# A change to a kernel

A Trainium2 kernel in Tile for eight cores. Each change is traced through the code before it is run; then its result is given, and at the end why.

## The inputs

From the reference program:

~~~python
D_MODEL = 1024
BATCH = 1
SEQ = 2048
DEPTH = 1
LRU_HEADS = 16
LRU_HEAD_DIM = 64
D_LRU = LRU_HEADS * LRU_HEAD_DIM
SC_GROUPS = 8
SC_GROUP_DIM = 64
D_SC = SC_GROUPS * SC_GROUP_DIM
D_MIX = D_LRU + D_SC
D_IN = 2 * D_LRU + 3 * D_SC
LRU_CONV_WIDTH = 4
SC_CONV_WIDTH = 3
RG_C = 8.0
D_FF = 3 * D_MODEL
FFN_CONV_WIDTH = 3
EPS = 1e-6
kernel_name = "hymba_style_rglru_shortconv_convffn"
_drawn_inputs = setup_float32
def setup_float32(seed: int = 0) -> dict:
    key = jax.random.key(0)
    ks = jax.random.split(key, 20)
    f32 = jnp.float32
    res_scale = (2.0 * DEPTH) ** -0.5
    x = jax.random.normal(ks[0], (BATCH, SEQ, D_MODEL), f32)
    norm1_g = 1.0 + 0.02 * jax.random.normal(ks[1], (DEPTH, D_MODEL), f32)
    w_in = jax.random.normal(ks[2], (DEPTH, D_MODEL, D_IN), f32) * D_MODEL ** -0.5
    lru_conv_w = jax.random.normal(ks[3], (DEPTH, LRU_CONV_WIDTH, D_LRU), f32) * LRU_CONV_WIDTH ** -0.5
    lru_conv_b = 0.02 * jax.random.normal(ks[4], (DEPTH, D_LRU), f32)
    lru_wa = jax.random.normal(ks[5], (DEPTH, LRU_HEADS, LRU_HEAD_DIM, LRU_HEAD_DIM), f32) * LRU_HEAD_DIM ** -0.5
    lru_ba = 0.02 * jax.random.normal(ks[6], (DEPTH, D_LRU), f32)
    lru_wx = jax.random.normal(ks[7], (DEPTH, LRU_HEADS, LRU_HEAD_DIM, LRU_HEAD_DIM), f32) * LRU_HEAD_DIM ** -0.5
    lru_bx = 0.02 * jax.random.normal(ks[8], (DEPTH, D_LRU), f32)
    u = jax.random.uniform(ks[9], (DEPTH, D_LRU), f32, minval=0.9, maxval=0.999)
    a0 = u ** (1.0 / RG_C)
    lru_lambda = jnp.log(a0) - jnp.log1p(-a0)
    sc_conv_w = jax.random.normal(ks[10], (DEPTH, SC_CONV_WIDTH, D_SC), f32) * SC_CONV_WIDTH ** -0.5
    w_out = jax.random.normal(ks[11], (DEPTH, D_MIX, D_MODEL), f32) * D_MIX ** -0.5 * res_scale
    norm2_g = 1.0 + 0.02 * jax.random.normal(ks[12], (DEPTH, D_MODEL), f32)
    w_up = jax.random.normal(ks[13], (DEPTH, D_MODEL, 2 * D_FF), f32) * D_MODEL ** -0.5
    ffn_conv_w = jax.random.normal(ks[14], (DEPTH, FFN_CONV_WIDTH, 2 * D_FF), f32) * FFN_CONV_WIDTH ** -0.5
    w_down = jax.random.normal(ks[15], (DEPTH, D_FF, D_MODEL), f32) * D_FF ** -0.5 * res_scale
    final_g = 1.0 + 0.02 * jax.random.normal(ks[16], (D_MODEL,), f32)
    return {"x": x, "norm1_g": norm1_g, "w_in": w_in, "lru_conv_w": lru_conv_w,
            "lru_conv_b": lru_conv_b, "lru_wa": lru_wa, "lru_ba": lru_ba, "lru_wx": lru_wx,
            "lru_bx": lru_bx, "lru_lambda": lru_lambda, "sc_conv_w": sc_conv_w, "w_out": w_out,
            "norm2_g": norm2_g, "w_up": w_up, "ffn_conv_w": ffn_conv_w, "w_down": w_down,
            "final_g": final_g}
def setup_float32(seed=0):
    import zlib
    import numpy as np
    out = dict(_drawn_inputs(seed))
    spreads = {}
    factors = {'norm1_g': 3.493,
     'lru_ba': 55.859,
     'lru_bx': 57.883,
     'norm2_g': 17.363,
     'final_g': 8.176,
     'lru_conv_b': 5.713}
    for name, (base, spread) in spreads.items():
        noise = np.random.default_rng([zlib.crc32(name.encode()), seed]).standard_normal(out[name].shape)
        drawn = base * np.exp(spread * noise) if base else spread * noise
        out[name] = __import__('jax').numpy.asarray(drawn.astype(out[name].dtype))
    for name, factor in factors.items():
        out[name] = (out[name] * factor).astype(out[name].dtype)
    return out
def setup_inputs():
    return {k: jnp.asarray(v).astype(jnp.bfloat16) for k, v in setup_float32(0).items()}
~~~

## The kernel

This version passes the check below.

~~~python
import numpy as np
from contextlib import ExitStack
import concourse.bass as bass
from concourse import mybir
from concourse.masks import make_identity
from concourse.libnrt import PhysicalAddress
from concourse.replica_groups import get_dma_mask_from_physical, logical_to_physical_core_id
BF = mybir.dt.bfloat16
F32 = mybir.dt.float32
ACTF = mybir.ActivationFunctionType
OP = mybir.AluOpType
EPS = 1e-6
NB = 10
NW = 8
GS = 6
WS = 0
def input_shard_spec():
    return {"x": (None, ("core_a", "core_b", "hbm"), None)}
def kernel(tc, ins, outs):
    nc = tc.nc
    out = outs[0]
    x = ins["x"]
    groups = [list(range(8))]
    V, S, G, T = nc.vector, nc.scalar, nc.gpsimd, nc.tensor
    blk_np = np.kron(np.eye(3, dtype=np.float32), np.ones((8, 8), np.float32))
    blk_dram = nc.inline_tensor(blk_np, name="blk_tab")
    with tc.sbuf_pool(name="const", bufs=1) as cp, \
         tc.sbuf_pool(name="ring", bufs=NB) as ring, \
         tc.sbuf_pool(name="act", bufs=1) as ap_, \
         tc.psum_pool(name="ps", bufs=8) as pp:
        def ps(shape, dt=F32):
            return pp.tile(shape, dt, tag="ps", name="ps")
        eng = mybir.EngineType
        ms = ExitStack()
        ms.enter_context(tc.manual_schedule(engines={eng.PE, eng.Activation, eng.DVE, eng.Pool, eng.SP}))
        epst = cp.tile([128, 1], F32, name="epst")
        V.memset(epst[:], EPS)
        S.preload_act_table_set("natural_log_exp_and_others")
        junkw = cp.tile([128, 512], BF, name="junkw")
        V.memset(junkw[:], 0.0)
        ones = cp.tile([128, 128], BF, name="ones")
        V.memset(ones[:], 1.0)
        WG = cp.tile([128, 2, 8, 128], BF, name="WG")
        V.memset(WG[:], 0.0)
        mtab = cp.tile([128, 8], F32, name="mtab")
        V.memset(mtab[:], 1.0)
        V.memset(mtab[:, 0:1], 0.0)
        ss1 = cp.tile([128, 2, 2], F32, name="ss1")
        warm = cp.tile([128, 1], F32, name="warm")
        x0 = cp.tile([128, 1024], BF, name="x0")
        x1t = cp.tile([128, 1024], BF, name="x1t")
        xl = cp.tile([24, 128], BF, name="xl")
        idm = cp.tile([24, 24], BF, name="idm")
        evh = cp.tile([24, 8, 128], BF, name="evh")
        nc.sync.dma_start(out=x0[:], in_=x[0, 0:128, :])
        nc.sync.dma_start(out=xl[:], in_=x[0, 253:256, :].rearrange("t (d q) -> (t d) q", q=128))
        S.dma_start(out=x1t[:], in_=x[0, 128:256, :])
        p_act = nc.scalar.partition_id()
        p_dve = nc.vector.partition_id()
        def rows(a):
            return a.flatten().rearrange("(r q) -> r q", q=128)
        P0 = cp.tile([16, 128], BF, name="P0")
        P1 = cp.tile([56, 128], BF, name="P1")
        P2 = cp.tile([100, 128], BF, name="P2")
        P3 = cp.tile([72, 128], BF, name="P3")
        ident = cp.tile([128, 128], BF, name="ident")
        identf = cp.tile([128, 128], F32, name="identf")
        blk = cp.tile([24, 24], F32, name="blk")
        make_identity(nc, ident[:])
        G.dma_start(out=P0[0:8, :], in_=rows(ins["norm1_g"][:, :]))
        G.dma_start(out=P0[8:16, :], in_=rows(ins["lru_lambda"][:, :]))
        nc.sync.dma_start(out=blk[:], in_=blk_dram[:, :])
        every = ap_.tile([128, 128], F32, name="every")
        stT = ap_.tile([16, 128], F32, name="stT")
        xst = ExitStack()
        xcc = xst.enter_context(tc.collective(replica_groups=groups, shared_outs=[evh[:], every[:]], sems=2))
        inc = xcc.remote_dma_broadcast_einops(evh[:], xl[:], remote_sem=xcc.sems[1], repeat="R p f -> S p R f")
        nc.sync.dma_start(out=P1[0:32, :], in_=rows(ins["lru_conv_w"][0, :, :]))
        nc.sync.dma_start(out=P1[32:40, :], in_=rows(ins["lru_conv_b"][:, :]))
        nc.sync.dma_start(out=P1[40:48, :], in_=rows(ins["lru_ba"][:, :]))
        nc.sync.dma_start(out=P1[48:56, :], in_=rows(ins["lru_bx"][:, :]))
        make_identity(nc, identf[:])
        xcc.wait_inc(xcc.sems[1], inc, acquire=[evh[:]])
        wup_ps = ps([128, 512])
        g1 = cp.tile([128, 16], F32, name="g1")
        tpg = ps([128, 1024], BF)
        for i in range(NW):
            if i == 7:
                T.transpose(out=tpg[:, 0:16], in_=P0[:], identity=ident[0:16, 0:16])
            T.matmul(out=wup_ps[:], lhsT=ones[:], rhs=junkw[:], start=True, stop=True)
        def load_gates():
            for gi, nme in enumerate(["lru_wa", "lru_wx"]):
                wv = ins[nme][0].rearrange("(c t) i j -> t i c j", t=2)
                for t2 in range(2):
                    nc.sync.dma_start(out=WG[64 * t2:64 * t2 + 64, gi, :, 64 * t2:64 * t2 + 64], in_=wv[t2])
        fw = rows(ins["ffn_conv_w"][0, :, :])
        def chunk_in(w, c0, parts=1, between=None):
            t = ring.tile([128, 8, 512], BF, tag="w", name="w")
            src = w[0].rearrange("(k p) n -> p k n", p=128)[:, :, c0:c0 + 512]
            kk = 512 // parts
            for i in range(parts):
                nc.sync.dma_start(out=t[:, :, i * kk:(i + 1) * kk], in_=src[:, :, i * kk:(i + 1) * kk])
                if i == 0 and between:
                    between()
            return t
        def chunk_row(w, r0):
            t = ring.tile([128, 4, 1024], BF, tag="w", name="w")
            src = w[0][r0:r0 + 512, :].rearrange("(k p) n -> p k n", p=128)
            nc.sync.dma_start(out=t[:], in_=src)
            return t
        nc.sync.dma_start(out=P2[0:12, :], in_=rows(ins["sc_conv_w"][0, :, :]))
        win = {}
        for n, c0 in enumerate([0, 2560, 512, 3072, 2048, 1024, 1536]):
            win[c0] = chunk_in(ins["w_in"], c0, parts=2 if n < 3 else 1)
            if n == 0:
                load_gates()
            if n == 2:
                nc.sync.dma_start(out=P2[12:20, :], in_=rows(ins["norm2_g"][:, :]))
                nc.sync.dma_start(out=P2[20:92, :], in_=fw[0:72, :])
                nc.sync.dma_start(out=P3[:], in_=fw[72:144, :])
                nc.sync.dma_start(out=P2[92:100, :], in_=rows(ins["final_g"][:].unsqueeze(0)))
        wout = {c: chunk_row(ins["w_out"], c * 512) for c in (2, 0)}
        wup = {}
        wdn = []
        def load_up():
            wout[1] = chunk_row(ins["w_out"], 512)
            for c in range(6):
                wup[c] = chunk_in(ins["w_up"], c * 512)
                wup[c + 6] = chunk_in(ins["w_up"], 3072 + c * 512)
            wdn.extend(chunk_row(ins["w_down"], c * 512) for c in range(6))
        hT = ap_.tile([128, 8, 259], BF, name="hT")
        with tc.sbuf_pool(name="nrm", bufs=1) as np_:
            junk = np_.tile([128, 1024], BF, name="junk")
            junk2 = np_.tile([128, 1024], BF, name="junk2")
            rs1 = cp.tile([128, 2], F32, name="rs1")
            ssum = cp.tile([128, 2], F32, name="ssum")
            ssh = cp.tile([24, 1], F32, name="ssh")
            rsh = cp.tile([24, 1], F32, name="rsh")
            sp = cp.tile([128, 8], F32, name="sp")
            nat = cp.tile([128, 8], F32, name="nat")
            ch = cp.tile([128, 1, 8], F32, name="ch")
            xns = [np_.tile([128, 1024], BF, name="xn0"), np_.tile([128, 1024], BF, name="xn1")]
            xnh = np_.tile([24, 128], BF, name="xnh")
            def ssq(c):
                xx = (x0, x1t)[c]
                S.activation(out=junk[:, 0:512], in_=xx[:, 0:512], func=ACTF.Square, accum_out=ss1[:, c, 0:1])
                V.scalar_tensor_tensor(out=junk2[:, 0:512], in0=xx[:, 512:1024], scalar=1.0, in1=xx[:, 512:1024],
                                       op0=OP.mult, op1=OP.mult, accum_out=ss1[:, c, 1:2])
            def rsq(o, i, n):
                S.activation(out=o, in_=i, func=ACTF.Ln, scale=1.0 / 1024, bias=epst[0:n, :])
                S.activation(out=o, in_=o, func=ACTF.Exp, scale=-0.5)
            def ln(o, i, n):
                S.activation(out=o, in_=i, func=ACTF.Ln, scale=1.0 / 1024, bias=epst[0:n, :])
            def ex(o):
                S.activation(out=o, in_=o, func=ACTF.Exp, scale=-0.5)
            shp = ps([128, 512])
            ssq(0)
            V.tensor_add(ssum[:, 0:1], ss1[:, 0, 0:1], ss1[:, 0, 1:2])
            ssq(1)
            V.tensor_add(ssum[:, 1:2], ss1[:, 1, 0:1], ss1[:, 1, 1:2])
            V.tensor_copy(g1[:], tpg[:, 0:16])
            V.tensor_scalar(out=idm[:], in0=ident[0:24, 0:24], scalar1=mtab[0:24, bass.ds(p_dve, 1)], scalar2=None, op0=OP.mult)
            for i in range(2):
                T.matmul(out=wup_ps[:], lhsT=ones[:], rhs=junkw[:], start=True, stop=True)
            ln(rs1[:, 0:1], ssum[:, 0:1], 128)
            ex(rs1[:, 0:1])
            ln(rs1[:, 1:2], ssum[:, 1:2], 128)
            ex(rs1[:, 1:2])
            V.tensor_scalar(out=xns[0][:], in0=x0[:], scalar1=rs1[:, 0:1], scalar2=None, op0=OP.mult)
            V.tensor_scalar(out=xns[1][:], in0=x1t[:], scalar1=rs1[:, 1:2], scalar2=None, op0=OP.mult)
            slot = evh[:, bass.ds((p_act + 7) % 8, 1), :].rearrange("p r q -> p (r q)")
            S.activation(out=nat[:], in_=g1[:, 8:16], func=ACTF.Abs)
            S.activation(out=junk[0:24, 0:128], in_=slot, func=ACTF.Square, accum_out=ssh[:])
            S.activation(out=nat[:], in_=nat[:], func=ACTF.Exp, scale=-1.0)
            tps = [ps([128, 2, 512], BF) for _ in range(5)]
            where = [(0, 0), (0, 1), (1, 0), (1, 1), (2, 0), (2, 1), (3, 0), (4, 0)]
            for c in range(2):
                for d in range(8):
                    b, e = where[d]
                    T.transpose(out=tps[b][:, e, c * 128:c * 128 + 128], in_=xns[c][:, d * 128:(d + 1) * 128],
                                identity=ident[:])
                if c == 0:
                    T.matmul(out=shp[0:24, 0:1], lhsT=blk[:], rhs=ssh[:], start=True, stop=True)
            ln(rsh[:], shp[0:24, 0:1], 24)
            S.activation(out=nat[:], in_=nat[:], func=ACTF.Ln, bias=1.0)
            ex(rsh[:])
            S.activation(out=xnh[:], in_=slot, func=ACTF.Copy, scale=rsh[:])
            T.matmul(out=shp[:, 64:88], lhsT=xnh[:], rhs=idm[:], start=True, stop=True)
            for d in range(8):
                b, e = where[d]
                if d in (4, 5, 7):
                    S.activation(out=hT[:, d, 3:259], in_=tps[b][:, e, 0:256], func=ACTF.Copy, scale=g1[:, d:d + 1])
                else:
                    V.tensor_scalar(out=hT[:, d, 3:259], in0=tps[b][:, e, 0:256], scalar1=g1[:, d:d + 1], scalar2=None,
                                    op0=OP.mult)
                if d == 7:
                    S.activation(out=sp[:], in_=g1[:, 8:16], func=ACTF.Relu, scale=-1.0)
                if d == 1:
                    V.tensor_tensor(out=hT[:, :, 0:3], in0=shp[:, 64:88].rearrange("p (t d) -> p d t", d=8),
                                    in1=g1[:, 0:8].unsqueeze(2).to_broadcast([128, 8, 3]), op=OP.mult)
        V.tensor_tensor(out=sp[:], in0=sp[:], in1=nat[:], op=OP.add)
        V.tensor_scalar(out=ch[:, 0, :], in0=sp[:], scalar1=-4.0, scalar2=None, op0=OP.mult)
        par = cp.tile([128, 56], F32, name="par")
        tp = ps([128, 1024], BF)
        T.transpose(out=tp[:, 0:56], in_=P1[:], identity=ident[0:56, 0:56])
        V.tensor_copy(par[:], tp[:, 0:56])
        def lw(i, ct): return par[:, i * 8 + ct:i * 8 + ct + 1]
        def lb(ct): return par[:, 32 + ct:33 + ct]
        par2 = cp.tile([128, 172], F32, name="par2")
        def sw(i, ct): return par2[:, i * 4 + ct:1 + i * 4 + ct]
        def g2(d): return par2[:, 12 + d:13 + d]
        def FWQ(i, ft):
            q = 20 + i * 48 + ft
            return q + 8 if q >= 92 else q
        def fwc(i, ft):
            q = FWQ(i, ft)
            return par2[:, q:q + 1]
        hb = cp.tile([128, 16], F32, name="hb")
        V.tensor_scalar(out=hb[:], in0=par[:, 40:56], scalar1=0.5, scalar2=None, op0=OP.mult)
        def zmm(col, q0):
            w = win[(col // 512) * 512]
            cc = col % 512
            pt = ps([128, 512])
            n = 259 - q0
            for i, k in enumerate((0, 1, 4, 2, 3, 5, 6, 7)):
                T.matmul(out=pt[:, 0:n], lhsT=w[:, k, cc:cc + 128], rhs=hT[:, k, q0:259], start=(i == 0), stop=(i == 7))
            return pt
        y = ap_.tile([128, 12, 256], BF, name="y")
        xb1 = ap_.tile([128, 8, 256], BF, name="xb1")
        with tc.sbuf_pool(name="lru", bufs=1, reuse_waits="tile") as lp, \
                tc.sbuf_pool(name="lru2", bufs=3, reuse_waits="tile") as lp2:
            xc = lp.tile([128, 8, 256], BF, name="xc")
            av = lp.tile([128, 8, 256], F32, name="av")
            th = lp.tile([128, 8, 256], F32, name="th")
            bv = lp.tile([128, 8, 256], BF, name="bv")
            gel = lp.tile([128, 8, 256], BF, name="gel")
            sr = lp.tile([128, 8], F32, name="sr")
            st = lp.tile([128, 16], F32, name="st")
            trh = lp.tile([128, 8, 256], F32, name="trh")
            csb = lp.tile([128, 4, 258], BF, name="csb")
            tt_ = lp.tile([128, 4, 258], BF, name="tt_")
            bsb = lp.tile([128, 4, 256], BF, name="bsb")
            zp, rp, ip, tr, ti, la = {}, {}, {}, {}, {}, {}
            pq = []
            def pool_fill(n):
                for _ in range(min(n, len(pq))):
                    pq.pop(0)()
            def conv(ct, fill=()):
                fill = list(fill) + [lambda: None] * 2
                t0 = lp2.tile([128, 256], F32, name="t0")
                z = zp.pop(ct)
                S.activation(out=t0[:], in_=z[:, 3:259], func=ACTF.Identity, scale=lw(3, ct), bias=lb(ct))
                t1 = lp2.tile([128, 256], F32, name="t1")
                V.scalar_tensor_tensor(out=t1[:], in0=z[:, 2:258], scalar=lw(2, ct), in1=t0[:], op0=OP.mult, op1=OP.add)
                fill[0]()
                t2 = lp2.tile([128, 256], F32, name="t2")
                V.scalar_tensor_tensor(out=t2[:], in0=z[:, 1:257], scalar=lw(1, ct), in1=t1[:], op0=OP.mult, op1=OP.add)
                fill[1]()
                V.scalar_tensor_tensor(out=xc[:, ct, :], in0=z[:, 0:256], scalar=lw(0, ct), in1=t2[:], op0=OP.mult, op1=OP.add)
            def gates(ct):
                rp[ct] = ps([128, 512])
                T.matmul(out=rp[ct][:, 0:256], lhsT=WG[:, 0, ct, :], rhs=xc[:, ct, :], start=True, stop=True)
                ip[ct] = ps([128, 512])
                T.matmul(out=ip[ct][:, 0:256], lhsT=WG[:, 1, ct, :], rhs=xc[:, ct, :], start=True, stop=True)
                S.activation(out=trh[:, ct, :], in_=rp.pop(ct)[:, 0:256], func=ACTF.Tanh, scale=0.5, bias=hb[:, ct:ct + 1],
                             accum_out=sr[:, ct:ct + 1])
                ti[ct] = lp2.tile([128, 256], BF, name="ti")
                S.activation(out=ti[ct][:], in_=ip.pop(ct)[:, 0:256], func=ACTF.Tanh, scale=0.5, bias=hb[:, 8 + ct:9 + ct])
                la[ct] = lp2.tile([128, 256], F32, name="la")
                G.tensor_scalar(out=la[ct][:], in0=trh[:, ct, :], scalar1=1.0, scalar2=ch[:, 0, ct:ct + 1], op0=OP.add, op1=OP.mult)
                pool_fill(2)
            def decay(ct):
                S.activation(out=av[:, ct, :], in_=la[ct][:], func=ACTF.Exp)
                S.activation(out=th[:, ct, :], in_=la.pop(ct)[:], func=ACTF.Tanh, scale=-0.5)
            def drive_a(ct):
                V.scalar_tensor_tensor(out=bv[:, ct, :], in0=ti.pop(ct)[:], scalar=1.0, in1=xc[:, ct, :], op0=OP.add, op1=OP.mult)
            def drive_b(ct):
                V.scalar_tensor_tensor(out=bv[:, ct, :], in0=av[:, ct, :], scalar=1.0, in1=bv[:, ct, :], op0=OP.add, op1=OP.mult)
            cps, xps, bps, c0s = {}, {}, {}, {}
            def sc_mm(ct, which):
                if which == 0:
                    cps[ct] = zmm(2560 + ct * 128, 1)
                elif which == 1:
                    xps[ct] = zmm(3072 + ct * 128, 1)
                else:
                    bps[ct] = zmm(2048 + ct * 128, 3)
            def sc_c(ct):
                S.activation(out=csb[:, ct, :], in_=cps.pop(ct)[:, 0:258], func=ACTF.Copy)
            def sc_x(ct):
                V.tensor_tensor(out=tt_[:, ct, :], in0=xps.pop(ct)[:, 0:258], in1=csb[:, ct, :], op=OP.mult)
            def sc_conv(ct):
                c0 = lp.tile([128, 256], F32, name=f"c0_{ct}")
                c1 = lp2.tile([128, 256], F32, name="c1")
                c0s[ct] = c0
                pq.extend([
                    lambda: G.tensor_scalar(out=c0[:], in0=tt_[:, ct, 0:256], scalar1=sw(0, ct), scalar2=0.0, op0=OP.mult, op1=OP.add),
                    lambda: G.tensor_scalar(out=c1[:], in0=tt_[:, ct, 1:257], scalar1=sw(1, ct), scalar2=0.0, op0=OP.mult, op1=OP.add),
                    lambda: G.tensor_add(c0[:], c0[:], c1[:]),
                    lambda: G.tensor_scalar(out=c1[:], in0=tt_[:, ct, 2:258], scalar1=sw(2, ct), scalar2=0.0, op0=OP.mult, op1=OP.add),
                    lambda: G.tensor_add(c0[:], c0[:], c1[:]),
                ])
            def sc_y(ct):
                G.tensor_tensor(out=y[:, 8 + ct, :], in0=bsb[:, ct, :], in1=c0s.pop(ct)[:], op=OP.mult)
            def sc_b(ct):
                S.activation(out=bsb[:, ct, :], in_=bps.pop(ct)[:, 0:256], func=ACTF.Copy)
            def zl(i):
                zp[i] = zmm(i * 128, 0)
            def lag(i):
                return [lambda: drive_a(i), lambda: drive_b(i)] if i >= 0 else ()
            zl(0)
            zl(1)
            conv(0)
            S.preload_act_table_set("exp_and_others")
            zl(2)
            conv(1)
            zl(3)
            conv(2)
            gates(0)
            decay(0)
            sc_mm(0, 0)
            conv(3, lag(0))
            gates(1)
            sc_c(0)
            decay(1)
            sc_mm(1, 0)
            sc_mm(2, 0)
            zl(4)
            conv(4, lag(1))
            gates(2)
            sc_c(1)
            decay(2)
            sc_mm(3, 0)
            zl(5)
            conv(5, lag(2))
            gates(3)
            sc_c(2)
            decay(3)
            tpp = ps([128, 1024], BF)
            T.transpose(out=tpp[:, 0:100], in_=P2[:], identity=ident[0:100, 0:100])
            T.transpose(out=tpp[:, 100:172], in_=P3[:], identity=ident[0:72, 0:72])
            V.tensor_copy(par2[:], tpp[:, 0:172])
            zl(6)
            conv(6, lag(3))
            gates(4)
            sc_c(3)
            decay(4)
            zl(7)
            sc_mm(0, 1)
            sc_x(0)
            sc_conv(0)
            conv(7, lag(4))
            gates(5)
            decay(5)
            sc_mm(1, 1)
            sc_x(1)
            sc_conv(1)
            gates(6)
            decay(6)
            sc_mm(2, 1)
            sc_mm(3, 1)
            gates(7)
            decay(7)
            drive_a(5)
            s1 = lp.tile([128, 8], F32, name="s1")
            drive_a(6)
            drive_b(5)
            drive_a(7)
            V.scalar_tensor_tensor(out=s1[:], in0=sr[:], scalar=256.0, in1=ch[:, 0, :], op0=OP.add, op1=OP.mult)
            drive_b(6)
            drive_b(7)
            for ct in (2, 3):
                sc_x(ct)
                sc_conv(ct)
            S.activation(out=st[:, 0:8], in_=s1[:], func=ACTF.Exp)
            thb = lp.tile([128, 8, 256], BF, name="thb")
            for c0, c1 in ((0, 2), (2, 5), (5, 8)):
                S.activation(out=thb[:, c0:c1, :], in_=th[:, c0:c1, :], func=ACTF.Sqrt, scale=0.25)
            S.activation(out=warm[:], in_=th[:, 7, 0:1], func=ACTF.Gelu_apprx_tanh)
            for ct in range(4):
                sc_mm(ct, 2)
                sc_b(ct)
            pool_fill(99)
            for ct in range(4):
                sc_y(ct)
            def drive_c(ct):
                V.tensor_tensor(out=bv[:, ct, :], in0=bv[:, ct, :], in1=thb[:, ct, :], op=OP.mult)
            def scan1(ct):
                V.tensor_tensor_scan(out=trh[:, ct, 0:256], data0=av[:, ct, 0:256], data1=bv[:, ct, 0:256], initial=0.0,
                                     op0=OP.mult, op1=OP.add)
            drive_c(0)
            for ct in range(8):
                if ct < 7:
                    drive_c(ct + 1)
                scan1(ct)
            V.tensor_copy(st[:, 8:16].unsqueeze(2), trh[:, :, 255:256])
            def gate(ct):
                gp = zmm(1024 + ct * 128, 3)
                S.activation(out=gel[:, ct, :], in_=gp[:, 0:256], func=ACTF.Gelu_apprx_tanh)
            for ct in range(GS):
                gate(ct)
            def xtr(c):
                xx = (x0, x1t)[c]
                xp = ps([128, 8, 128], BF)
                for d in range(8):
                    T.transpose(out=xp[:, d, :], in_=xx[:, d * 128:(d + 1) * 128], identity=ident[:])
                return xp
            xp0 = xtr(0)
            stp = ps([128, 512])
            T.transpose(out=stp[0:16, 0:128], in_=st[:], identity=identf[:])
            V.tensor_copy(stT[:], stp[0:16, 0:128])
            recv = xcc.sems[0]
            inc = xcc.remote_dma_broadcast_einops(every[:].rearrange_multi_partition("(r p) f -> r p f", r=8), stT[:],
                                                  remote_sem=recv, repeat="R p f -> S R p f")
            xcc.wait_inc(recv, inc, acquire=[every[:]])
            xst.close()
            gatet = lp.tile([16, 1], F32, name="gatet")
            nc.sync.dma_start(out=gatet[:], in_=every[112:128, 0:1])
            load_up()
            xT = lp.tile([128, 8, 256], BF, name="xT")
            for ct in range(GS, 8):
                gate(ct)
            S.activation(out=xT[:, :, 0:128], in_=xp0[:], func=ACTF.Copy)
            xp1 = xtr(1)
            V.tensor_copy(xT[:, :, 128:256], xp1[:])
            wps = [ps([128, 512]) for _ in range(7)]
            def wsc(ks, ds_):
                for k in ks:
                    for d in ds_:
                        T.matmul(out=wps[d][:, 0:256], lhsT=wout[2][:, k, d * 128:(d + 1) * 128], rhs=y[:, 8 + k, :],
                                 start=(k == 0), stop=False)
            wsc(range(WS), range(7))
            evp = ps([128, 512])
            T.transpose(out=evp[:, 0:128], in_=every[:], identity=identf[:])
            AA = lp.tile([128, 8, 9], F32, name="AA")
            HH = lp.tile([128, 8, 9], F32, name="HH")
            V.memset(AA[:], 0.0)
            V.memset(HH[:], 0.0)
            ev = evp[:, 0:128].rearrange("p (r s c) -> p s c r", r=8, s=2)
            V.tensor_copy(AA[:, :, 1:9], ev[:, 0])
            V.tensor_copy(HH[:, :, 1:9], ev[:, 1])
            CC = lp.tile([128, 72], F32, name="CC")
            V.tensor_tensor_scan(out=CC[:], data0=AA[:].rearrange("p a b -> p (a b)"),
                                 data1=HH[:].rearrange("p a b -> p (a b)"), initial=0.0, op0=OP.mult, op1=OP.add)
            car = lp.tile([128, 8], F32, name="car")
            V.tensor_copy(car[:].unsqueeze(2), CC[:].rearrange("p (a b) -> p a b", b=9)[:, :, bass.ds(p_dve, 1)])
            wsc(range(WS, 4), range(7))
            wps.append(ps([128, 512]))
            wsc(range(4), [7])
            for ct in range(8):
                hs = lp2.tile([128, 256], BF, name="hs")
                V.tensor_tensor_scan(out=hs[:], data0=av[:, ct, :], data1=bv[:, ct, :], initial=car[:, ct:ct + 1],
                                     op0=OP.mult, op1=OP.add)
                V.tensor_tensor(out=y[:, ct, :], in0=hs[:], in1=gel[:, ct, :], op=OP.mult)
            for k in range(6):
                for d in range(8):
                    T.matmul(out=wps[d][:, 0:256], lhsT=wout[k // 4][:, k % 4, d * 128:(d + 1) * 128], rhs=y[:, k, :],
                             start=False, stop=False)
            for d in range(8):
                for k in (6, 7):
                    T.matmul(out=wps[d][:, 0:256], lhsT=wout[1][:, k % 4, d * 128:(d + 1) * 128], rhs=y[:, k, :],
                             start=False, stop=(k == 7))
            x1g = ap_.tile([128, 8, 256], BF, name="x1g")
            sq = ap_.tile([128, 8, 256], BF, name="sq")
            S.activation(out=warm[:], in_=epst[:], func=ACTF.Abs_reciprocal_sqrt)
            for d in range(8):
                V.tensor_tensor(out=xb1[:, d, :], in0=wps[d][:, 0:256], in1=xT[:, d, :], op=OP.add)
                S.activation(out=x1g[:, d, :], in_=xb1[:, d, :], func=ACTF.Copy, scale=g2(d))
                if d % 2 == 0:
                    G.tensor_tensor(out=sq[:, d, :], in0=xb1[:, d, :], in1=xb1[:, d, :], op=OP.mult)
                else:
                    V.tensor_tensor(out=sq[:, d, :], in0=xb1[:, d, :], in1=xb1[:, d, :], op=OP.mult)
        ms.close()
        ssp = ps([128, 512])
        for d in range(8):
            T.matmul(out=ssp[:, 0:256], lhsT=ones[:], rhs=sq[:, d, :], start=(d == 0), stop=(d == 7))
        rs2 = ap_.tile([128, 256], F32, name="rs2")
        S.activation(out=rs2[:], in_=ssp[:, 0:256], func=ACTF.Abs_reciprocal_sqrt, scale=1.0 / 1024, bias=epst[:])
        h2 = ap_.tile([128, 8, 256], BF, name="h2")
        for d in range(8):
            V.tensor_tensor(out=h2[:, d, :], in0=x1g[:, d, :], in1=rs2[:], op=OP.mult)
        with tc.sbuf_pool(name="ffn", bufs=3, reuse_waits="tile") as fp, tc.sbuf_pool(name="fin", bufs=1, reuse_waits="tile") as fin:
            gT = fin.tile([128, 24, 256], BF, name="gT")
            ub = fin.tile([128, 2, 48, 2], F32, name="ub")
            ubr = fin.tile([128, 8, 96], F32, name="ubr")
            fw3 = fin.tile([128, 3, 48], F32, name="fw3")
            for i in range(3):
                for h in range(2):
                    G.tensor_copy(fw3[:, i, 24 * h:24 * h + 24], par2[:, FWQ(i, 24 * h):FWQ(i, 24 * h) + 24])
            def upmm(col, src):
                w = wup[col // 512]
                cc_ = col % 512
                pt = ps([128, 512])
                for k in range(8):
                    T.matmul(out=pt[:, 0:256], lhsT=w[:, k, cc_:cc_ + 128], rhs=src[:, k, :], start=(k == 0), stop=(k == 7))
                return pt
            for f in range(24):
                raw = f < 2
                us = [upmm(hf * 3072 + f * 128, x1g if raw else h2) for hf in range(2)]
                if raw:
                    for hf in range(2):
                        sc_ = fp.tile([128, 512], F32, name="us")
                        V.tensor_tensor(out=sc_[:, 0:256], in0=us[hf][:, 0:256], in1=rs2[:], op=OP.mult)
                        us[hf] = sc_
                a0, a1, res = [], [], []
                for hf in range(2):
                    a0.append(fp.tile([128, 256], F32, name=f"a0_{hf}"))
                    S.activation(out=a0[hf][:, 2:256], in_=us[hf][:, 2:256], func=ACTF.Copy, scale=fwc(2, hf * 24 + f))
                    if raw:
                        S.activation(out=ub[:, 0, hf * 24 + f, :], in_=us[hf][:, 0:2], func=ACTF.Copy)
                        S.activation(out=ub[:, 1, hf * 24 + f, :], in_=us[hf][:, 254:256], func=ACTF.Copy)
                    else:
                        S.activation(out=ub[:, :, hf * 24 + f, :],
                                     in_=us[hf][:, 0:508].rearrange("p (a b) -> p a b", b=254)[:, :, 0:2], func=ACTF.Copy)
                for hf in range(2):
                    a1.append(fp.tile([128, 256], F32, name=f"a1_{hf}"))
                    V.scalar_tensor_tensor(out=a1[hf][:, 2:256], in0=us[hf][:, 1:255], scalar=fwc(1, hf * 24 + f),
                                           in1=a0[hf][:, 2:256], op0=OP.mult, op1=OP.add)
                for hf in range(2):
                    res.append(fp.tile([128, 256], BF, name=f"a2_{hf}"))
                    V.scalar_tensor_tensor(out=res[hf][:, 2:256], in0=us[hf][:, 0:254], scalar=fwc(0, hf * 24 + f),
                                           in1=a1[hf][:, 2:256], op0=OP.mult, op1=OP.add)
                gg = fp.tile([128, 256], BF, name="gg")
                S.activation(out=gg[:, 2:256], in_=res[0][:, 2:256], func=ACTF.Gelu_apprx_tanh)
                G.tensor_tensor(out=gT[:, f, 2:256], in0=gg[:, 2:256], in1=res[1][:, 2:256], op=OP.mult)
            dfg = fin.tile([128, 8, 128], BF, name="dfg")
            for d in range(8):
                G.tensor_scalar(out=dfg[:, d, :], in0=ident[:], scalar1=par2[:, 92 + d:93 + d], scalar2=0.0,
                                op0=OP.mult, op1=OP.add)
            p_sp = nc.sync.partition_id()
            pieces = [(128, 128, 4), (0, 80, 5), (80, 48, 6)]
            points = {(0, 1): {21: 1}, (1, 0): {7: 2}, (1, 1): {12: 1}, (2, 0): {6: 2}}
            NP = len(pieces)
            evs = []
            for p, (_, n, _) in enumerate(pieces):
                if p < 2:
                    evs.append([ring.tile([128, 4, 1024], BF, tag="w", name="w") for _ in range(2)])
                else:
                    evs.append([fin.tile([n, 3, 1024], BF, name=f"evn{p}"), fin.tile([n, 4, 1024], BF, name=f"evf{p}")])
            ev_aps = [e[:] for pair in evs for e in pair]
            ms.enter_context(tc.manual_schedule(engines={eng.PE, eng.Activation, eng.DVE, eng.Pool, eng.SP}))
            with tc.collective(replica_groups=groups, shared_outs=ev_aps + [ubr[:]], sems=2 * NP + 1) as cc:
                pend = []
                def flush(k=None):
                    for _ in range(len(pend) if k is None else min(k, len(pend))):
                        pend.pop(0)()
                def down(acc, f, ds_, d0, t0, n, start, stop):
                    for j, d in enumerate(ds_):
                        T.matmul(out=acc[:, (d - d0) * n:(d - d0 + 1) * n],
                                 lhsT=wdn[f // 4][:, f % 4, d * 128:(d + 1) * 128], rhs=gT[:, f, t0:t0 + n],
                                 start=start and j == 0, stop=stop and j == len(ds_) - 1)
                def finish_group(p, acc, d0, d1, st_):
                    t0, n, _ = pieces[p]
                    g = d1 - d0
                    x2, sq3, fps, ssq = st_
                    V.tensor_tensor(out=x2[:, d0:d1, :], in0=acc[:, 0:g * n].rearrange("p (a b) -> p a b", b=n),
                                    in1=xb1[:, d0:d1, t0:t0 + n], op=OP.add)
                    S.activation(out=sq3[:, d0:d1, :], in_=x2[:, d0:d1, :], func=ACTF.Square)
                    def mm():
                        for d in range(d0, d1):
                            T.matmul(out=fps[d // 4][0:n, (d % 4) * 128:(d % 4 + 1) * 128], lhsT=x2[:, d, :], rhs=dfg[:, d, :],
                                     start=True, stop=True)
                        for d in range(d0, d1):
                            T.matmul(out=ssq[0:n, 0:1], lhsT=sq3[:, d, :], rhs=ones[:, 0:1], start=(d == 0), stop=(d == 7))
                    pend.append(mm)
                def finish_piece(p, st_):
                    t0, n, _ = pieces[p]
                    x2, sq3, fps, ssq = st_
                    def fin_():
                        rs = fin.tile([n, 1], F32, name=f"rs3_{p}")
                        S.activation(out=rs[:], in_=ssq[0:n, 0:1], func=ACTF.Abs_reciprocal_sqrt, scale=1.0 / 1024,
                                     bias=epst[0:n, :])
                        fo = fin.tile([n, 1024], BF, name=f"fo{p}")
                        S.activation(out=fo[:, 0:512], in_=fps[0][0:n, :], func=ACTF.Copy, scale=rs[:])
                        V.tensor_scalar(out=fo[:, 512:1024], in0=fps[1][0:n, :], scalar1=rs[:], scalar2=None, op0=OP.mult)
                        send(p, fo)
                    pend.append(fin_)
                def send(p, fo):
                    t0, n, _ = pieces[p]
                    ev = [evs[p][0][0:n, 0:3, :], evs[p][1][0:n, 0:4, :]]
                    dst = out[0].rearrange("(r t) f -> t r f", r=8)[t0:t0 + n]
                    for arm in tc.SwitchCoreId([eng.Pool], n=128):
                        r = arm.logical % 8
                        tgt = logical_to_physical_core_id(arm.logical - r, arm.node_id_4)
                        pa = PhysicalAddress.from_phys(tgt)
                        if r == 0:
                            for h, qs in enumerate((range(1, 4), range(4, 8))):
                                total = 0
                                for q in qs:
                                    src = logical_to_physical_core_id(arm.logical + q, arm.node_id_4)
                                    total += get_dma_mask_from_physical(src, tgt).bit_count()
                                cc.wait_inc(cc.sems[2 * p + h], total, acquire=[ev[h]])
                        else:
                            cc.remote_dma(ev[r // 4][:, (r - 1) % 4 if r < 4 else r - 4, :], fo[:], remote_sem=cc.sems[2 * p + r // 4], pid=pa.pnc,
                                          routing_id=pa.rid, dma_engine_mask=get_dma_mask_from_physical(arm.pa.phys, tgt))
                    nc.sync.dma_start(out=dst[:, 0, :], in_=fo[:], cond=(p_sp == 0))
                    nc.sync.dma_start(out=dst[:, 1:4, :], in_=ev[0], cond=(p_sp == 0))
                    nc.sync.dma_start(out=dst[:, 4:8, :], in_=ev[1], cond=(p_sp == 0))
                cc.wait_entry_barrier(synchronizes=ev_aps + [ubr[:]])
                inc = cc.remote_dma_broadcast_einops(ubr[:], ub[:, 1].rearrange("p a b -> p (a b)"), remote_sem=cc.sems[2 * NP],
                                                     repeat="R p f -> S p R f")
                cc.wait_inc(cc.sems[2 * NP], inc, acquire=[ubr[:]])
                ext = fin.tile([128, 48, 4], F32, name="ext")
                rx = fin.tile([128, 48, 2], F32, name="rx")
                rt = fin.tile([128, 48, 2], F32, name="rt")
                gx = fin.tile([128, 24, 2], F32, name="gx")
                def w3(i):
                    return fw3[:, i, :].unsqueeze(2).to_broadcast([128, 48, 2])
                V.tensor_copy(ext[:, :, 2:4], ub[:, 0])
                V.tensor_tensor(out=rx[:], in0=ext[:, :, 2:4], in1=w3(2), op=OP.mult)
                V.tensor_scalar(out=ext[:, :, 0:2], in0=ubr[:, bass.ds((p_dve + 7) % 8, 1), :].rearrange("p r (a b) -> p (r a) b", b=2),
                                scalar1=mtab[:, bass.ds(p_dve, 1)], scalar2=None, op0=OP.mult)
                for i in (1, 0):
                    V.tensor_tensor(out=rt[:], in0=ext[:, :, i:i + 2], in1=w3(i), op=OP.mult)
                    V.tensor_tensor(out=rx[:], in0=rx[:], in1=rt[:], op=OP.add)
                S.activation(out=gx[:], in_=rx[:, 0:24, :], func=ACTF.Gelu_apprx_tanh)
                V.tensor_tensor(out=gT[:, :, 0:2], in0=gx[:], in1=rx[:, 24:48, :], op=OP.mult)
                S.activation(out=warm[:], in_=epst[:], func=ACTF.Abs_reciprocal_sqrt)
                for p, (t0, n, da) in enumerate(pieces):
                    accs = [ps([128, 512]) for _ in range(2)]
                    st_ = (fin.tile([128, 8, n], BF, name=f"x2_{p}"), fin.tile([128, 8, n], BF, name=f"sq3_{p}"),
                           [ps([128, 512]) for _ in range(2)], ps([128, 512]))
                    grp = [(0, da), (da, 8)]
                    split = 14 if p == 0 else 0
                    for f in range(split):
                        for a in range(2):
                            down(accs[a], f, range(*grp[a]), grp[a][0], t0, n, f == 0, False)
                    for a in range(2):
                        for f in range(split, 24):
                            down(accs[a], f, range(*grp[a]), grp[a][0], t0, n, f == 0, f == 23)
                            flush(points.get((p, a), {}).get(f, 0))
                        finish_group(p, accs[a], *grp[a], st_)
                    finish_piece(p, st_)
                flush()
            ms.close()
~~~

## The check

Each version is built for the chip and then run in the instruction-level simulator with its race detector on. The run must end, and the outputs must be finite and agree with the reference within bounds. A version can fail by a data race, a semaphore race, a deadlock, NaN or inf, wrong values, a read of memory that it has not written, or a refusal by the build. The simulator fills memory that was never written with NaN and refuses most reads of bytes that still belong to an earlier tile. Tile gives a tile its slot at its first write; tiles of one tag take their slots in the order in which the code first writes them, while other ready work may be reordered; a deadlock over slots is found when the kernel is built. The race detector takes semaphore waits and drains, with what follows from them, as order. Queue order serves between TensorE's matmuls and transposes, except in the row-tile case below; on another engine it does not order a compute instruction's write after an earlier compute instruction's read, whatever the distance. It also counts as data races, when nothing orders them, two engines on one PSUM bank and 32-partition quadrant, reads included; two matmuls from different row tiles of one tiling mode into one bank and quadrant; and two Pool instructions in which different Q7 cores both read or both write the same 16 partitions, the cores being counted from each operand's start partition. A wait on an engine's compute instruction covers its earlier compute instructions. Most reads of SBUF or PSUM bytes last written under another tensor's name are refused, padding included.

## Change 1, to the kernel above

~~~diff
--- before.py
+++ after.py
@@ -184,9 +184,7 @@
             ln(rsh[:], shp[0:24, 0:1], 24)
             S.activation(out=nat[:], in_=nat[:], func=ACTF.Ln, bias=1.0)
             ex(rsh[:])
-            S.activation(out=xnh[:], in_=slot, func=ACTF.Copy, scale=rsh[:])
-            T.matmul(out=shp[:, 64:88], lhsT=xnh[:], rhs=idm[:], start=True, stop=True)
-            for d in range(8):
+            for d in (0, 1, 2, 4, 3, 5, 6, 7):
                 b, e = where[d]
                 if d in (4, 5, 7):
                     S.activation(out=hT[:, d, 3:259], in_=tps[b][:, e, 0:256], func=ACTF.Copy, scale=g1[:, d:d + 1])
@@ -195,7 +193,9 @@
                                     op0=OP.mult)
                 if d == 7:
                     S.activation(out=sp[:], in_=g1[:, 8:16], func=ACTF.Relu, scale=-1.0)
-                if d == 1:
+                if d == 4:
+                    S.activation(out=xnh[:], in_=slot, func=ACTF.Copy, scale=rsh[:])
+                if d == 3:
                     V.tensor_tensor(out=hT[:, :, 0:3], in0=shp[:, 64:88].rearrange("p (t d) -> p d t", d=8),
                                     in1=g1[:, 0:8].unsqueeze(2).to_broadcast([128, 8, 3]), op=OP.mult)
         V.tensor_tensor(out=sp[:], in0=sp[:], in1=nat[:], op=OP.add)
@@ -217,11 +217,19 @@
             return par2[:, q:q + 1]
         hb = cp.tile([128, 16], F32, name="hb")
         V.tensor_scalar(out=hb[:], in0=par[:, 40:56], scalar1=0.5, scalar2=None, op0=OP.mult)
-        def zmm(col, q0):
+        def zmm(col, q0, split=False):
             w = win[(col // 512) * 512]
             cc = col % 512
             pt = ps([128, 512])
             n = 259 - q0
+            if split:
+                ks = (0, 1, 4, 2, 3, 5, 6, 7)
+                for i, k in enumerate(ks):
+                    T.matmul(out=pt[:, 3:259], lhsT=w[:, k, cc:cc + 128], rhs=hT[:, k, 3:259], start=(i == 0), stop=(i == 7))
+                T.matmul(out=shp[:, 64:88], lhsT=xnh[:], rhs=idm[:], start=True, stop=True)
+                for i, k in enumerate(ks):
+                    T.matmul(out=pt[:, 0:3], lhsT=w[:, k, cc:cc + 128], rhs=hT[:, k, 0:3], start=(i == 0), stop=(i == 7))
+                return pt
             for i, k in enumerate((0, 1, 4, 2, 3, 5, 6, 7)):
                 T.matmul(out=pt[:, 0:n], lhsT=w[:, k, cc:cc + 128], rhs=hT[:, k, q0:259], start=(i == 0), stop=(i == 7))
             return pt
~~~

### Trace

1. Hunks, in order.
 - Hunk 1 removes two instructions in front of the `d` loop: the Activation copy into `xnh` and the matmul `T.matmul(out=shp[:, 64:88], lhsT=xnh[:], rhs=idm[:], ...)`. The loop now runs `d` in the order 0, 1, 2, 4, 3, 5, 6, 7. It touches `hT` columns 3:259, the `tps` banks, `xnh`, and PSUM tile `shp`.
 - Hunk 2 puts the copy into `xnh` back at `d == 4`, and moves the vector read of `shp[:, 64:88]` from `d == 1` to `d == 3`.
 - Hunk 3 adds a parameter `split=False` to `zmm`, and a branch with two matmul groups and the `xnh` by `idm` matmul between them. It touches a `ps` tile, `shp` columns 64:88, `xnh` and `idm`.

2. The reordered loop. The table is `where = [(0,0),(0,1),(1,0),(1,1),(2,0),(2,1),(3,0),(4,0)]`.
 - First trip, `d = 0`: vector reads `tps[0][:, 0, 0:256]` and writes `hT[:, 0, 3:259]`.
 - Fourth trip, `d = 4`: Activation reads `tps[2][:, 0, 0:256]`.
 - Fifth trip, `d = 3`: vector reads `tps[1][:, 1, 0:256]`.
 - Last trip, `d = 7`: Activation reads `tps[4][:, 0, 0:256]` and then writes `sp`.

 Does any bank now meet two engines? `tps[0]`, `tps[1]` and `tps[3]` are read by vector only, `tps[2]` (4 and 5) and `tps[4]` by Activation only. Each `d` is still visited once, so all of `hT[:, 0:8, 3:259]` is written. The permutation loses nothing.

3. The moved Activation copy: `S.activation(out=xnh[:], in_=slot, func=ACTF.Copy, scale=rsh[:])`. Its inputs are `slot`, from `evh`, which `xcc.wait_inc(..., acquire=[evh[:]])` acquired, and `rsh`, written by `ln(rsh[:], shp[0:24, 0:1], 24)` and `ex(rsh[:])` before the loop. Both precede it in the code, and the dependency on `rsh` is tracked by tile. The shapes [24, 128] and [24, 1] are unchanged. The copy is sound on its own.

4. The moved vector read is
 `V.tensor_tensor(out=hT[:, :, 0:3], in0=shp[:, 64:88]..., in1=g1[:, 0:8]..., op=OP.mult)`.
 It needs a writer for `shp` columns 64:88 on all 128 partitions before it. In the earlier version that was the removed matmul. Which instruction of the new version writes these columns?
 - The only printed line with `out=shp[:, 64:88]` is now inside `if split:` in `zmm`.
 - The other write of `shp` is `T.matmul(out=shp[0:24, 0:1], lhsT=blk[:], rhs=ssh[:], ...)`, which covers one column and 24 partitions.

 So the question is whether the branch runs, and when.

5. When would `zmm` run with `split=True`? The callers, one by one:
 - `def zl(i): zp[i] = zmm(i * 128, 0)`: two positional arguments, `split` False.
 - `sc_mm`: `zmm(2560 + ct * 128, 1)`, `zmm(3072 + ct * 128, 1)`, `zmm(2048 + ct * 128, 3)`: False.
 - `gate`: `zmm(1024 + ct * 128, 3)`: False.

 No hunk alters any of them, and no other call is printed. The branch is dead code in this version, so the matmul from `xnh` and `idm` is never emitted. `xnh` and `idm` are written and never read.

6. Even were the branch taken, the order would matter. The vector read stands in the code in front of every `zmm` call, so a tracker that looks at earlier accesses would see the later matmul as a write after the read, not as its source. Since the branch is not taken, this adds nothing further; the read simply has no writer.

7. What lies in those PSUM bytes? The pool `ps` has `bufs=8` and a tag shared by all. First writes in code order:
 - `wup_ps` (warm-up matmul) takes slot 0.
 - `tpg` (transpose at `i == 7`) takes slot 1.
 - In the `c == 0` transposes, `tps[0]` through `tps[4]` take slots 2 to 6.
 - `shp` is first written by the `blk` matmul, after the `c == 0` transposes, and takes the eighth slot.

 Could that eighth bank carry earlier data? All eight tiles are first tenants, and `make_identity` is given `ident` and `identf`, which are in SBUF. So columns 64:88 of that bank have been written by nothing. A matmul with `start=True` clears written bits for the bank and quadrant it touches, and the Trainium skill, on PSUM, says that only bits are cleared and bytes it does not write keep their old data. No data is placed in 64:88 by the `blk` matmul.

8. Consequence followed on. The read covers [128, 8, 3], that is 24 fp32 columns by 128 partitions, all never written; the simulator fills such memory with NaN. The product would land in `hT[:, 0:8, 0:3]`. Then `zl(0)` reads `hT[:, k, 0:259]` for all `k`, so columns 0:3 of each `z` tile would be spoilt, then `conv` through `z[:, 2:258]`, then the gates, the scan and every token after. The masking through `mtab` does not rescue core 0: it was applied in `idm`, which no longer enters any computation. So the finding reaches every core, and the first event is the vector read itself.

9. Remaining places. The added matmul shapes in the dead branch (`pt[:, 3:259]`, N = 256; `pt[:, 0:3]`, N = 3) are not emitted, so neither their bank nor their accumulation flags matter here. `xnh` lives in pool `nrm`, which closes before `zmm` is defined; its use after closing is also never emitted. In the non-split path `zmm` is as it was. Bank sharing on `shp`: the Activation read of `shp[0:24, 0:1]` and the vector read of `shp[:, 64:88]` are on one bank; the `ln` is printed earlier, and tile serialises a same-bank pair of two engines. No pool tag grows, so there is no space question. No wait or semaphore was attached to the removed block by the printed code.

10. Weighing. One fault is certain on every schedule: the vector read of `shp[:, 64:88]` has no writer, because `split` is never passed. It is met in the prologue, before any output, and before any NaN could travel to a matmul. Nothing earlier in the code is affected. The forecast is a stop at a read of never-written PSUM; should the simulator merely let the fill value through, the same fault would surface as NaN shortly after.

Verdict before the run: it reads memory that it has not written, or goes out of bounds (chance of passing: 2 in 100).

### Result

The version read memory that it had not written, or went out of bounds.

~~~text
concourse.bass_interp.WorkerFailure: Worker process crashed during simulation: 1 (exit code 1), 2 (exit code 1), 3 (exit code 1), 4 (exit code 1), 5 (exit code 1), 6 (exit code 1), 7 (exit code 1), 8 (exit code 1)
Worker 1 raised RuntimeError: Attempt to read data for psum tensor ps_221 (id: 3) accessed memory that's uninitialized
(The other workers' errors are in this exception's `raised`, and on stderr.)
~~~

## Trying a fix

Steps 4 and 5 found this fault. The uninitialized psum tensor ps_221 (id: 3) that worker 1 reports is, by that account, shp; the message prints no columns. Workers 1 to 8 all crashed, as step 8 expected. A repair must supply the writer ahead of the read.

~~~diff
--- before.py
+++ after.py
@@ -141,5 +141,5 @@
             ch = cp.tile([128, 1, 8], F32, name="ch")
             xns = [np_.tile([128, 1024], BF, name="xn0"), np_.tile([128, 1024], BF, name="xn1")]
-            xnh = np_.tile([24, 128], BF, name="xnh")
+            xnh = cp.tile([24, 128], BF, name="xnh")
             def ssq(c):
                 xx = (x0, x1t)[c]
@@ -196,7 +196,4 @@
                 if d == 4:
                     S.activation(out=xnh[:], in_=slot, func=ACTF.Copy, scale=rsh[:])
-                if d == 3:
-                    V.tensor_tensor(out=hT[:, :, 0:3], in0=shp[:, 64:88].rearrange("p (t d) -> p d t", d=8),
-                                    in1=g1[:, 0:8].unsqueeze(2).to_broadcast([128, 8, 3]), op=OP.mult)
         V.tensor_tensor(out=sp[:], in0=sp[:], in1=nat[:], op=OP.add)
         V.tensor_scalar(out=ch[:, 0, :], in0=sp[:], scalar1=-4.0, scalar2=None, op0=OP.mult)
@@ -228,4 +225,6 @@
                     T.matmul(out=pt[:, 3:259], lhsT=w[:, k, cc:cc + 128], rhs=hT[:, k, 3:259], start=(i == 0), stop=(i == 7))
                 T.matmul(out=shp[:, 64:88], lhsT=xnh[:], rhs=idm[:], start=True, stop=True)
+                V.tensor_tensor(out=hT[:, :, 0:3], in0=shp[:, 64:88].rearrange("p (t d) -> p d t", d=8),
+                                in1=g1[:, 0:8].unsqueeze(2).to_broadcast([128, 8, 3]), op=OP.mult)
                 for i, k in enumerate(ks):
                     T.matmul(out=pt[:, 0:3], lhsT=w[:, k, cc:cc + 128], rhs=hT[:, k, 0:3], start=(i == 0), stop=(i == 7))
@@ -313,5 +312,5 @@
                 S.activation(out=bsb[:, ct, :], in_=bps.pop(ct)[:, 0:256], func=ACTF.Copy)
             def zl(i):
-                zp[i] = zmm(i * 128, 0)
+                zp[i] = zmm(i * 128, 0, split=(i == 0))
             def lag(i):
                 return [lambda: drive_a(i), lambda: drive_b(i)] if i >= 0 else ()
~~~

zl(0) now emits the matmul into shp, then the vector read, then the matmuls on hT columns 0:3. The second start=True clears bits of a finished group, so its data stay. xnh outlives nrm in const for 256 bytes per partition, against several KiB estimated free. shp holds its bank longer, but tp and the first z tile can follow wup_ps and tpg. The remaining risk is a dependency hidden by the first stop. Chance of passing: 88 in 100.

The patched version passed the check.

The run confirms that the read of `shp[:, 64:88]` now has its writer; the patched version was not run on a chip. It is a cure: the branch runs in `zl(0)`, with the `idm` matmul, the product and the three-column group in order. It gives up the product's place at `d == 3` and holds 256 bytes per partition in `const` for `xnh`. The need for `xnh`'s move to `const` is not proven.

## Why change 1 failed

The rule is in the message and the stated check: a PSUM read needs bytes that an emitted instruction has written. A reader is emitted where its line runs, while a producer behind an untaken branch is not emitted at all. In the passing kernel the `idm` matmul stood before the `d` loop, ahead of the reader at `d == 1`, and ran unconditionally.

A chip would be harmed (not run): the Trainium skill's PSUM page says that PSUM reads 0.0 for the first kernel in a fresh process and that data persists across later kernels, so the read would take zeros or leftovers into `hT[:, :, 0:3]` in place of the halo, by that account without an error.

The trace in hindsight. The forecast before the first run was right. Steps 4 and 5 decided it and hold. Step 7's eight first tenants of the `ps` tag (`wup_ps`, `tpg`, five `tps`, `shp`) and step 8's 8 by 3 equals 24 columns were recounted and agree. The doubt left in step 10, whether the simulator would let the fill value through as NaN, is settled: the PSUM read itself was refused. Step 9 remarked that `xnh` would be used after pool `nrm` closes; the patched version emits that use, but takes `xnh` from pool `const`. No step rested on a left-out line.

To carry over. When a change moves a producer into a branch or a function, check that some caller reaches it and that the moved producer is still emitted before every reader of its bytes.
